# A change to a kernel

A Trainium2 kernel in Tile. Each change is traced through the code before it is run; then its result is given, and at the end why.

## The inputs

From the reference program:

~~~python
D_MODEL = 1024
BATCH = 1
SEQ = 128
DEPTH = 1
DEC_BATCH = 1
DEC_SEQ = 512
PAST_LEN = 128
GRID_W = 64
HEAD_DIM = 64
A_HEADS = 8
A_KV_HEADS = 2
B_HEADS = 8
A_WIDTH = A_HEADS * HEAD_DIM
A_KV_WIDTH = A_KV_HEADS * HEAD_DIM
B_WIDTH = B_HEADS * HEAD_DIM
D_FF = 4 * D_MODEL
WIN_H = 8
WIN_W = 16
Q_BLOCK = 128
ROPE_BASE = 10000.0
ROPE_PAIRS = HEAD_DIM // 4
RMS_EPS = 1e-6
N_MOD = 6
IN_SPLITS = (A_WIDTH, A_KV_WIDTH, A_KV_WIDTH, B_WIDTH, B_WIDTH, B_WIDTH, D_MODEL, D_MODEL)
IN_WIDTH = sum(IN_SPLITS)
SPLIT_POINTS = tuple(int(i) for i in np.cumsum(IN_SPLITS)[:-1])
NEG_INF = -1e30
kernel_name = 'hybrid_dit_gqa_natten_prefix_step'
_drawn_inputs = setup_inputs
def setup_inputs(seed: int = 0) -> dict:
    key = jax.random.key(seed)
    ks = jax.random.split(key, 24)
    nrm = jax.random.normal
    f32 = jnp.float32
    d = D_MODEL
    return {
        'x_prompt': nrm(ks[0], (BATCH, SEQ, d), f32),
        'x_sample': nrm(ks[1], (DEC_BATCH, DEC_SEQ, d), f32),
        'cache_a_k': nrm(ks[2], (DEC_BATCH, DEPTH, PAST_LEN, A_KV_HEADS, HEAD_DIM), f32),
        'cache_a_v': nrm(ks[3], (DEC_BATCH, DEPTH, PAST_LEN, A_KV_HEADS, HEAD_DIM), f32),
        'cache_b_k': nrm(ks[4], (DEC_BATCH, DEPTH, PAST_LEN, B_HEADS, HEAD_DIM), f32),
        'cache_b_v': nrm(ks[5], (DEC_BATCH, DEPTH, PAST_LEN, B_HEADS, HEAD_DIM), f32),
        'c': nrm(ks[6], (DEC_BATCH, d), f32),
        'c_ctx': nrm(ks[7], (d,), f32),
        'w_mod': nrm(ks[8], (DEPTH, d, N_MOD * d), f32) * (0.5 * d ** -0.5),
        'b_mod': nrm(ks[9], (DEPTH, N_MOD * d), f32) * 0.01,
        'norm1_g': 1.0 + 0.01 * nrm(ks[10], (DEPTH, d), f32),
        'norm2_g': 1.0 + 0.01 * nrm(ks[11], (DEPTH, d), f32),
        'w_in': nrm(ks[12], (DEPTH, d, IN_WIDTH), f32) * d ** -0.5,
        'q_norm_g': 1.0 + 0.01 * nrm(ks[13], (DEPTH, HEAD_DIM), f32),
        'k_norm_g': 1.0 + 0.01 * nrm(ks[14], (DEPTH, HEAD_DIM), f32),
        'nat_bias': nrm(ks[15], (DEPTH, B_HEADS, 2 * WIN_H - 1, 2 * WIN_W - 1), f32) * 0.1,
        'w_br_a': nrm(ks[16], (DEPTH, A_WIDTH, d), f32) * A_WIDTH ** -0.5,
        'w_br_b': nrm(ks[17], (DEPTH, B_WIDTH, d), f32) * B_WIDTH ** -0.5,
        'w_out': nrm(ks[18], (DEPTH, d, d), f32) * d ** -0.5,
        'w_mlp_in': nrm(ks[19], (DEPTH, d, D_FF), f32) * d ** -0.5,
        'w_mlp_out': nrm(ks[20], (DEPTH, D_FF, d), f32) * D_FF ** -0.5,
        'final_norm_g': 1.0 + 0.01 * nrm(ks[21], (d,), f32),
    }
def setup_inputs(seed=0):
    import zlib
    import numpy as np
    out = dict(_drawn_inputs(seed))
    spreads = {}
    factors = {'cache_a_k': 8.0,
     'cache_a_v': 8.0,
     'cache_b_k': 5.364,
     'cache_b_v': 4.339,
     'b_mod': 3.775,
     'norm1_g': 6.096,
     'norm2_g': 8.0,
     'q_norm_g': 8.0,
     'k_norm_g': 5.818,
     'nat_bias': 8.0,
     'final_norm_g': 5.519}
    for name, (base, spread) in spreads.items():
        noise = np.random.default_rng([zlib.crc32(name.encode()), seed]).standard_normal(out[name].shape)
        drawn = base * np.exp(spread * noise) if base else spread * noise
        out[name] = __import__('jax').numpy.asarray(drawn.astype(out[name].dtype))
    for name, factor in factors.items():
        out[name] = (out[name] * factor).astype(out[name].dtype)
    return out
~~~

## The kernel

This version passes the check below. Parts that the changes do not touch are left out, as marked.

~~~python
import math
from contextlib import ExitStack
import numpy as np
import concourse.bass as bass
import concourse.tile as tile
from concourse import mybir
from concourse._compat import with_exitstack
F32 = mybir.dt.float32
F32R = mybir.dt.float32r
AF = mybir.ActivationFunctionType
OP = mybir.AluOpType
AX = mybir.AxisListType
P = 128
NT = 640
HT = 320
KT = 8
# ... lines 17 to 38 left out
Q0P = 0
RL = 1
OU = 1800
MG = 2
W2P = 2
WARM = 37
NMS = 9
WAH = (5, 6)
NST = 3
NB = 4
NU = 6
BLKPOOL = (("A12", "A22"), ())
# ... lines 51 to 56 stand in the diff
def trunk_layer(ctx: ExitStack, tc: tile.TileContext, xT, small_in, wmodA, wmodB, tabs, cacheK, cacheV, bias,
                w_in, w_br, w_out, w1, w2, yT, akT, avT, bkT, bvT):
    nc = tc.nc
    PE, ACT, DVE = nc.tensor, nc.scalar, nc.vector
    MISC = nc.gpsimd
    DQ = (nc.gpsimd, nc.sync, nc.scalar)
    cst = ctx.enter_context(tc.tile_pool(name="cst", bufs=1))
    sp = ctx.enter_context(tc.tile_pool(name="sp", bufs=1))
    wp = ctx.enter_context(tc.tile_pool(name="wp", bufs=1))
    hp_ = ctx.enter_context(tc.tile_pool(name="hp", bufs=1))
    banks = ExitStack()
    ctx.callback(banks.close)
    BANKS = {"pp": {"g": 2, "s": 3, "t": 2, "o": 1}, "pa": {"S": 2, "t": 2, "o": 1, "g": 1}}
    psum = {}
    def open_banks(kind, name):
        banks.close()
        psum["p"] = banks.enter_context(tc.tile_pool(name=name, bufs=1, space=bass.MemoryType.PSUM, reuse_waits="tile"))
# ... lines 74 to 76 left out
    ctx.callback(phase.close)
    cur = {}
    def open_phase(name, nu):
        phase.close()
        cur["p"] = phase.enter_context(tc.tile_pool(name=name, bufs=1, reuse_waits="tile"))
# ... lines 82 to 89 left out
    def v_tile(name):
        return cur["v"].tile([P, NT], F32R, tag="v", bufs=16, name=name)
    def tt_tile(name):
        return cur["p"].tile([P, NT], F32R, tag="tt", bufs=12, name=name)
# ... lines 94 to 110 left out
    p0 = open_phase("p0", 13)
# ... lines 112 to 122 left out
    DVE.tensor_scalar(qg, qk_g[:, 0:1], 0.125, None, op0=OP.mult)
    MS, W0S = {}, {}
    def mod_load(f):
        MS[f] = []
        for q in range(2):
            st = p0.tile([P, 1024], F32, tag="ms", bufs=NMS, name="ms")
            nc.sync.dma_start(st, wmodA[f, :, q * 1024:(q + 1) * 1024])
            MS[f].append(st)
    def w0_load(q):
        for n in FIRST:
            W0S[n, q] = p0.tile([P, 256], F32, tag="ws", bufs=6, name="ws")
            nc.sync.dma_start(W0S[n, q], w_in[n][:, q * 256:(q + 1) * 256])
    xs = []
    def x_load(f):
        x = u(f"x{f}")
        nc.sync.dma_start(x, xT[:, f, :])
        xs.append(x)
# ... lines 140 to 145 left out
    dr = ctx.enter_context(tc.tile_pool(name="dr", bufs=1, space=bass.MemoryType.DRAM))
    silu = dr.tile([2, KT, P], F32, name="silu")
    b1 = cst.tile([P, 48], F32, name="b1")
    DVE.tensor_scalar(b1, bm, 1.0, None, op0=OP.add)
# ... lines 150 to 159 left out
        ACT.activation(rstd[:, sl], p[:, :n], AF.Ln, bias=eps)
        ACT.activation(rstd[:, sl], rstd[:, sl], AF.Exp, scale=-0.5)
    def w_order():
        for n in AFILL:
            yield ("in", n), w_in[n]
        for n in BFILL:
            yield ("in", n), w_in[n]
        for n in range(KT):
            for key, src in ((("in", 18 + n), w_in[18 + n]), (("in", 26 + n), w_in[26 + n]), (("br", n), w_br[n])):
                if key[0] == "br" or key[1] not in GATES:
                    yield key, src
        for n in range(KT):
# ... lines 172 to 179 stand in the diff
        todo = later if todo is None else todo
        n = len(todo)
        for f in todo[:n]:
            f()
        del todo[:n]
    class Weights:
        def __init__(self):
            self.order = list(w_order())
            self.pos = {k: i for i, (k, _) in enumerate(self.order)}
            self.st, self.t = {}, {}
            self.nd = self.nc = self.live = self.busy = 0
            self.extra = False
        def feed(self):
            while self.nd < len(self.order) and self.busy < NST:
                key, src = self.order[self.nd]
                self.st[key] = st = wp.tile([P, KT, P], F32, tag="st", bufs=NST, name="wst")
                nc.sync.dma_start(st, src.rearrange("p (k n) -> p k n", k=KT))
                self.busy += 1
                self.nd += 1
        def conv(self):
            self.feed()
            key = self.order[self.nc][0]
            self.busy -= 1
            st = self.st.pop(key)
# ... lines 204 to 209 left out
            for ks in (slice(0, 4), slice(4, KT)) if key[0] == "in" else (slice(0, KT),):
                ACT.activation(hi[:, ks], st[:, ks], AF.Copy)
            if key in WPOOLSET:
                for ks in (slice(0, 4), slice(4, KT)) if key[0] == "in" else (slice(0, KT),):
                    nc.gpsimd.tensor_sub(lo[:, ks], st[:, ks], r32(hi[:, ks]))
# ... lines 215 to 218 left out
        def get(self, *key):
            i = self.pos[key]
            while self.nc <= i:
                self.conv()
            return self.t.pop(i)
        def done(self, *key):
            if key in EXTRA:
                self.extra = False
            else:
                self.live -= 2
            self.ahead()
        def ahead(self):
            while self.nc < len(self.order):
                key = self.order[self.nc][0]
# ... lines 233 to 237 left out
            if OPS:
                OPS[0].ahead()
    OPS = []
    WPOOLSET = {("in", n) for n in AFILL + BFILL} | {("out", n) for n in range(WPO, KT)} | {("w1", n) for n in range(WP1)}
    EXTRA = {("out", 4), ("w1", 0)}
    W = Weights()
    def gemm_k(ps, w, x, h, k, xk, first, last):
# ... lines 245 to 247 left out
        PE.matmul(ps, wh[:, k], xh[:, sl], start=first, stop=False)
        PE.matmul(ps, wh[:, k], xl[:, sl], start=False, stop=False)
        PE.matmul(ps, wl[:, k], xh[:, sl], start=False, stop=last)
    def gemm(ps, w, x, h, ks=range(KT)):
        ks = list(ks)
        for i, k in enumerate(ks):
            gemm_k(ps, w, x, h, k, i if len(ks) < KT else k, i == 0, i == len(ks) - 1)
    def split(dst, src, sl=slice(None)):
        ACT.activation(dst[0][:, sl], src[:, sl], AF.Copy)
        DVE.tensor_sub(dst[1][:, sl], src[:, sl], r32(dst[0][:, sl]))
    SEGS = {0: ((slice(0, P), 0), (slice(P, HT), 1)), 1: ((slice(HT, NT), 1),),
            2: ((slice(0, P), 0), (slice(P, NT), 1))}
    def modulate(todo, rstd, h, between=None):
        todo = [(dst, x, s, sh, u("xm")) for dst, x, s, sh in todo]
        for dst, x, s, sh, t in todo:
            for sl, g in SEGS[h]:
                DVE.scalar_tensor_tensor(t[:, sl], x[:, sl], s[:, g:g + 1], rstd[:, sl], op0=OP.mult, op1=OP.mult)
        if between:
            between()
        for dst, x, s, sh, t in todo:
            for sl, g in SEGS[h]:
                ACT.activation(dst[0][:, sl], t[:, sl], AF.Identity, bias=sh[:, g:g + 1])
        for dst, x, s, sh, t in todo:
            for sl, g in SEGS[h]:
                DVE.scalar_tensor_tensor(dst[1][:, sl], t[:, sl], sh[:, g:g + 1], r32(dst[0][:, sl]),
                                         op0=OP.add, op1=OP.subtract)
    mean = [ps_s() for _ in HALVES]
    pm = [ps_o(), ps_t()]
    W0 = [tuple(p0.tile([P, KT, P], F32R, tag="w0", bufs=6, name="w0") for _ in "hl") for _ in FIRST]
    b0 = [f() for f in (ps_s, ps_s, ps_s, ps_t, ps_g, ps_g)]
    acc0 = [(b0[2 * i][:, :HT], b0[2 * i + 1][:, :HT]) for i in range(3)]
    H1, rows, ss, xm, rstd = [], {}, {}, {}, u("rstd")
    def warm(n):
        for _ in range(n):
# ... lines 282 to 287 left out
    def mod_rows(f):
        rows[f] = p0.tile([P, 256], F32, tag="mrow", bufs=2, name="mrow")
        ACT.activation(rows[f], pm[f % 2][:, :256], AF.Copy)
    def mod_cols(f):
# ... lines 292 to 295 left out
        DVE.tensor_scalar(sh, p[:, 256:258], bm[:, f:f + 1], None, op0=OP.add)
        DVE.tensor_scalar(s, p[:, 258:260], b1[:, 8 + f:9 + f], gn[:, 0, f:f + 1], op0=OP.add, op1=OP.mult)
        ss[f] = sh, s
    def h_scaled(f):
        xm[f] = u("xm")
        for sl, g in SEGS[2]:
            DVE.scalar_tensor_tensor(xm[f][:, sl], xs[f][:, sl], ss[f][1][:, g:g + 1], rstd[:, sl],
                                     op0=OP.mult, op1=OP.mult)
    def h_hi(f):
        H1.append(h_pair(f"h{f}"))
        for sl, g in SEGS[2]:
            ACT.activation(H1[f][0][:, sl], xm[f][:, sl], AF.Identity, bias=ss[f][0][:, g:g + 1])
    def h_lo(f):
        for sl, g in SEGS[2]:
            DVE.scalar_tensor_tensor(H1[f][1][:, sl], xm[f][:, sl], ss[f][0][:, g:g + 1], r32(H1[f][0][:, sl]),
                                     op0=OP.add, op1=OP.subtract)
# ... lines 312 to 316 left out
    def w0_conv(q):
        for i, n in enumerate(FIRST):
            ks = slice(2 * q, 2 * q + 2)
            st = W0S[n, q].rearrange("p (k n) -> p k n", k=2)
            ACT.activation(W0[i][0][:, ks], st, AF.Copy)
            nc.gpsimd.tensor_sub(W0[i][1][:, ks], st, r32(W0[i][0][:, ks]))
    with tc.manual_schedule(engines={e.engine for e in (PE, ACT, DVE, nc.gpsimd, nc.sync)}):
# ... lines 324 to 330 left out
        DVE.tensor_scalar(sc_e, sc_e, 1.0, None, op0=OP.add)
        DVE.reciprocal(sc_e, sc_e)
        DVE.tensor_mul(sc_e, sc_e, cc)
        DVE.tensor_scalar(b1, bm, 1.0, None, op0=OP.add)
        warm(WARM)
        sq = []
        for f in range(KT):
            sq.append(u("sq"))
# ... lines 339 to 341 left out
        for h in range(2):
            PE.matmul(mean[h][:, :HT], ones, sq[KT - 2][:, HALVES[h]], start=True, stop=False)
        for h in range(2):
            PE.matmul(mean[h][:, :HT], ones, sq[KT - 1][:, HALVES[h]], start=False, stop=True)
        for h, sl in enumerate(HALVES):
            ACT.activation(rstd[:, sl], mean[h][:, :HT], AF.Ln, bias=eps)
# ... lines 348 to 362 left out
        for f in range(KT - 1):
# ... lines 364 to 386 left out
            if f in WAH:
                W.conv()
# ... lines 389 to 409 left out
    def qk_squares(src, buf=None):
        sq = (buf or rf)("qsq")
        ACT.activation(sq[:, :HT], src, AF.Square)
        return sq
    def qk_scale(raw, g, h, sq, bank=ps_x, src=None, buf=None):
        sl = HALVES[h]
        src = raw[:, sl] if src is None else src
        pt = bank()
        PE.matmul(pt[:, :HT], blk, sq[:, :HT], start=True, stop=True)
        rs = (buf or rf)("qrs")
        ACT.activation(rs[:, :HT], pt[:, :HT], AF.Ln, bias=eps)
        ACT.activation(rs[:, :HT], rs[:, :HT], AF.Exp, scale=-0.5)
        DVE.scalar_tensor_tensor(raw[:, sl], src, g, rs[:, :HT], op0=OP.mult, op1=OP.mult)
    def rope(raw, eng=DVE, eng2=None, buf=None):
        lat = raw[:, P:NT]
# ... lines 425 to 429 left out
    def half(e):
        return slice(64 * e, 64 * e + 64)
    def q_part(qs, e, sl, src):
        ACT.activation(qs[half(e), sl], src[half(e)], AF.Copy, scale=0.125)
        DVE.scalar_tensor_tensor(qs[half(1 - e), sl], src[half(e)], 0.125, r32(qs[half(e), sl]),
                                 op0=OP.mult, op1=OP.subtract)
    def qa_part(qs, e, raw, eng):
        ACT.activation(qs[half(e)], raw[half(e)], AF.Copy)
        eng.tensor_sub(qs[half(1 - e)], raw[half(e)], r32(qs[half(e)]))
# ... lines 439 to 456 left out
    def v_stack(raw, cvp, bank=ps_x):
        v = kp.tile([P, 6 * 256], F32R, tag="V", bufs=2, name="vst")
        def piece(*parts):
            for t0, n in parts:
                if t0 == 5:
                    s = cvp
                else:
                    s = bank()
                    for j in range(n):
                        PE.transpose(s[:, j * P:(j + 1) * P], raw[:, (t0 + j) * P:(t0 + j + 1) * P], ident)
# ... lines 467 to 500 left out
    class HeadA:
# ... lines 502 to 521 left out
        def T(self, t):
# ... lines 523 to 543 left out
    class HeadB:
# ... lines 545 to 570 left out
        def T(self, gi):
# ... lines 572 to 597 left out
    class CtxPair:
# ... lines 599 to 602 left out
        def S(self, _):
            j = self.j
            if self.mixer == "a":
                qs, ks = AQ[j], (AK[j // 2],) * 2
            else:
                qs, ks = BQS[j], BK[j]
# ... lines 609 to 622 left out
        def T(self, _):
# ... lines 624 to 637 left out
    AQ, BQS, BK, BV = {}, {}, {}, {}
    after = []
# ... lines 640 to 648 left out
    def fill_tile(n, F):
# ... lines 650 to 655 left out
        raw = qs = None
        for h in range(2):
# ... lines 658 to 672 left out
            else:
                if h == 0:
                    raw = kr_tile() if kind == "bk" else o_tile("raw")
# ... lines 676 to 706 left out
        else:
            DQ[QG].dma_start(spill[GATES.index(n)], raw)
    class Filler:
        def __init__(self):
            self.todo = list(AFILL + BFILL)
# ... lines 712 to 714 left out
            self.posts = []
        def flush(self, n=4):
            for _ in range(min(n, len(self.posts))):
                self.posts.pop(0)()
        def step(self):
            while True:
                if self.cur is None:
                    if not self.todo or not (self.allowed or self.todo[0] in GATES):
                        return None
                    if self.todo[0] not in GATES:
                        self.allowed -= 1
                    self.cur = fill_tile(self.todo.pop(0), self)
# ... lines 727 to 730 left out
        def spend(self, ns):
            self.debt += ns
            while self.debt > 0:
# ... lines 734 to 741 left out
        def half_end(self):
            while self.cur is not None and self.step():
                pass
        def until(self, what):
            while what not in ready:
                if self.cur is None and self.posts:
                    self.flush()
                elif self.step() is None:
                    assert self.posts, what
                    self.flush()
    F = Filler()
    pe_order = ctx.enter_context(ExitStack())
    pass
    qraw, vraw = (o_tile("raw") for _ in range(2))
# ... lines 756 to 768 left out
    AK = k_stack(k_split(kraw, NT + P), 1, NT + P, (DQ[1],) * 2)
    AQ[0] = [qs_tile() for _ in range(2)]
# ... lines 771 to 784 left out
    def attention(units):
        prev = pend = None
        for cur_u in units + [None]:
            if isinstance(cur_u, HeadB) and "S" in psum["n"]:
# ... lines 789 to 791 left out
                while after:
                    after.pop(0)()
                open_banks("pp", "pb")
            if cur_u is not None:
# ... lines 796 to 798 left out
                elif isinstance(cur_u, HeadB) and BO[cur_u.j] is None:
                    BO[cur_u.j] = o_tile(f"bo{cur_u.j}")
                    F.allowed += 3
                i = units.index(cur_u)
                for x in units[i:i + 2]:
# ... lines 804 to 806 left out
            for i in range(steps):
                t, new = 0, None
                todo, after[:] = list(after), []
# ... lines 810 to 812 left out
                F.spend(max(0, STEP[psum["kind"]] - t - (520 if tail else 0) - (470 if pend else 0) - 500 * len(todo)))
                if tail:
                    _, new = prev.T(i)
                if pend is not None:
                    pend()
                for f in todo:
# ... lines 819 to 823 left out
        while after:
            after.pop(0)()
    todo = []
    for j in range(4):
        todo += [HeadA(2 * j), HeadA(2 * j + 1), CtxPair("a", j)]
    for j in range(4):
        todo += [HeadB(2 * j), HeadB(2 * j + 1), CtxPair("b", j)]
    attention(todo)
    pe_order.close()
    open_phase("late", NU)
    v_pool = ExitStack()
    ctx.callback(v_pool.close)
    cur["v"] = v_pool.enter_context(tc.tile_pool(name="v", bufs=1, side="right", reuse_waits="tile"))
    mod_pool = ExitStack()
    ctx.callback(mod_pool.close)
    dp = mod_pool.enter_context(tc.tile_pool(name="mods", bufs=1, reuse_waits="tile"))
    parts = cst.tile([P, 2, 32, 2], F32, name="parts")
    mods = parts[:, 0]
# ... lines 842 to 844 left out
    def mods_done(n0, n1):
        m = mods[:, n0:n1]
        DVE.tensor_add(m, parts[:, 0, n0:n1], parts[:, 1, n0:n1])
# ... lines 848 to 852 left out
    def late_mods():
        cb = [tt_tile("cb") for _ in range(4)]
# ... lines 855 to 858 left out
        for n in MODS:
            st = dp.tile([P, 1024], F32, tag="ms", bufs=3, name="wmt")
            MISC.dma_start(st, wmodB[n])
            for q in range(2):
                for i in range(2):
                    t = dp.tile([P, 512], F32, tag="mt", bufs=2, name="mt")
                    DVE.scalar_tensor_tensor(t, st[:, q * 512:(q + 1) * 512], 1.0, r32(cb[2 * q + i][:, :512]), op0=OP.mult,
                                             op1=OP.mult, accum_out=parts[:, q, n, i:i + 1])
                if q == 0:
                    yield
            if n in (7, 31):
                mods_done(n - 7, n + 1)
            elif 16 <= n < 24 and n % MG == MG - 1:
                mods_done(n - 8 - MG + 1, n - 8 + 1)
                mods_done(n - MG + 1, n + 1)
            yield
    lm = late_mods()
    lm_n = [0, 0]
    def mod_step(n=1):
        for _ in range(min(n, 64 - lm_n[0])):
            next(lm)
            lm_n[0] += 1
    def mod_pace(used, pe=3220):
        lm_n[1] = min(lm_n[1] + pe - used, 4000)
        while lm_n[1] > 0 and lm_n[0] < 64:
            mod_step()
            lm_n[1] -= MCOST
    def mod(chunk, f):
        return mods[:, 8 * chunk + f]
    def sigmoid(ps, s=None):
        s = s or u("sg")
        ACT.activation(s[:, :HT], ps, AF.Exp, scale=-1.0)
        ACT.activation(s[:, :HT], s[:, :HT], AF.Ln, bias=1.0)
        ACT.activation(s[:, :HT], s[:, :HT], AF.Exp, scale=-1.0)
        return s
    class Units:
        n = 0
        def ps(self):
            self.n += 1
            return (ps_g, ps_s, ps_t, ps_s, ps_g, ps_s, ps_t)[self.n % 7]()[:, :HT]
    un = Units()
    manual = ExitStack()
    ctx.callback(manual.close)
    if MAN:
        manual.enter_context(tc.manual_schedule(engines={(DVE.engine, ACT.engine, PE.engine)[i] for i in MAN}))
    AOS, BOS = [], []
    for j in range(4):
        for src, dst in ((AO[j], AOS), (BO[j], BOS)):
            d = (tt_tile("osh"), o_tile("osl", F32R))
            split(d, src)
            dst.append(d)
    M = []
    for n in range(KT):
        wa, wb = (None if g in GATES else W.get("in", g) for g in (18 + n, 26 + n))
        wr = W.get("br", n)
        m = (v_tile("mh"), v_tile("ml"))
        sg = {}
        for i, w in enumerate((wa, wb)):
            for h in range(2):
                if w is None:
                    s = u("sg")
                    MISC.dma_start(s[:, :HT], spill[GATES.index(18 + 8 * i + n)][:, HALVES[h]])
                    sg[i, h] = sigmoid(s[:, :HT], s)
# ... lines 922 to 925 left out
                mod_pace(650)
            if w is not None:
                W.done()
        for h in range(2):
            sl = HALVES[h]
            for i, src in enumerate((AOS, BOS)):
                ps = un.ps()
                gemm(ps, wr, src, h, range(4 * i, 4 * i + 4))
                DVE.tensor_mul(sg[i, h][:, :HT], ps, sg[i, h][:, :HT])
            DVE.tensor_add(sg[0, h][:, :HT], sg[0, h][:, :HT], sg[1, h][:, :HT])
            ACT.activation(m[0][:, sl], sg[0, h][:, :HT], AF.Copy)
            DVE.tensor_sub(m[1][:, sl], sg[0, h][:, :HT], r32(m[0][:, sl]))
            mod_pace(2600 if n < KT - 1 else 5000)
        W.done()
        M.append(m)
    mod_step(16 - lm_n[0])
    def order(n, tail):
        a = [(i, h) for i in range(n - tail) for h in range(2)]
        return a + [(i, h) for h in range(2) for i in range(n - tail, n)]
    side = []
    def unit(w, x, h):
        ps = un.ps()
        flush_later()
        for k in range(KT):
            gemm_k(ps, w, x, h, k, k, k == 0, k == KT - 1)
            if k == 3 and side:
                side.pop(0)()
        if side:
            side.pop(0)()
        return ps
    def units(todo, x, late):
        bank = [un.ps() for _ in todo]
        for ks in (range(late), range(late, KT)):
            for ps, (w, h) in zip(bank, todo):
                for k in ks:
                    gemm_k(ps, w, x, h, k, k, k == 0, k == KT - 1)
                if side:
                    side.pop(0)()
        return bank
    def add_gated(n, ps, h, chunk):
        off = HALVES[h].start
        for sl, g in SEGS[h]:
            DVE.scalar_tensor_tensor(X1[n][:, sl], ps[:, sl.start - off:sl.stop - off], mod(chunk, n)[:, g:g + 1],
                                     X1[n][:, sl], op0=OP.mult, op1=OP.add)
# ... lines 970 to 972 left out
    def norm2(fs, h):
        mod_step(16 + 4 * (fs.stop + -fs.stop % MG) - lm_n[0])
        modulate([(H2[f], X1[f], mod(2, f), mod(1, f)) for f in fs], rstd2, h)
    X1 = {}
    acc2, rstd2 = u("acc2"), u("rstd2")
    H2 = [h_pair(f"hh{f}") for f in range(KT)]
    Wt = {}
    for n, h in order(KT, 4):
        if n not in Wt:
            Wt[n] = W.get("out", n)
            X1[n] = o_tile(f"x1_{n}")
            nc.sync.dma_start(X1[n], xT[:, n, :])
        ps = unit(Wt[n], M, h)
        if h:
            W.done("out", n)
        add_gated(n, ps, h, 0)
        sq = sq_add(acc2, X1[n], n, HALVES[h])
        if n < KT - 4 or h == 0 and n < KT - 1:
            mod_pace(OU)
        elif n == KT - 1:
            side += norm_pieces(acc2, sq, rstd2, h, lambda fs, h=h: norm2(fs, h))
# ... lines 994 to 997 left out
    def relu2(dst, src, h):
        r, sl = u("rl"), HALVES[h]
        ACT.activation(r[:, :HT], src, AF.Relu)
        if RL:
            ACT.activation(r[:, :HT], r[:, :HT], AF.Square)
            ACT.activation(dst[0][:, sl], r[:, :HT], AF.Copy)
        else:
            ACT.activation(dst[0][:, sl], r[:, :HT], AF.Square)
        def rest():
            if not RL:
                DVE.tensor_mul(r[:, :HT], r[:, :HT], r[:, :HT])
# ... lines 1009 to 1015 stand in the diff
        def cut(dst, src, sl0, sl1):
# ... lines 1017 to 1022 stand in the diff
            raw[2] = u("t12")
            DVE.tensor_sub(raw[2][:, L0], raw[0][:, L1], raw[0][:, L0])
            cut((T[0][k], T[0][k]), raw[2][:, L0], L0, L1)
        def p1():
            DVE.tensor_sub(raw[2][:, L1], raw[1][:, L1], raw[2][:, L0])
            cut((T[1][k], T[1][k]), raw[2][:, L1], L0, L1)
# ... lines 1029 to 1073 stand in the diff
                    yield 2, c, n, o
    SEQ = list(products())
    class Operands:
        def __init__(self):
            self.st = {}
            self.loads = []
            for l, c, n, o in SEQ:
                k = (l, c, n, "A" if o in ("A11", "A12") else "B")
                if k not in self.loads:
                    self.loads.append(k)
            self.t = {}
            self.nl = self.nc = 0
            self.busy = {"A": 0, "B": 0}
        def src(self, l, c, n, e):
            return (w1[8 * c + 2 * n + e] if l == 1 else w2[c, 2 * n + e]).rearrange("p (k n) -> p k n", k=KT)
        def feed(self):
            while self.nl < len(self.loads):
                l, c, n, x = self.loads[self.nl]
                if x == "A":
                    if W.nd < len(W.order) or W.busy + self.busy["A"] >= NST:
# ... lines 1094 to 1102 stand in the diff
                    nc.gpsimd.dma_start(t[:, 0:4], self.src(l, c, n, 0)[:, 0:4], accum_op=OP.add)
                self.busy[x] += 1
                self.nl += 1
        def free(self, *k):
            del self.st[k]
            self.busy[k[3]] -= 1
        def conv(self):
            self.feed()
            l, c, n, o = SEQ[self.nc]
            k = (l, c, n, "A" if o in ("A11", "A12") else "B")
            t = self.st[k]
            t = t[:, 0:4] if o in ("A11", "S3", "S2", "S4") else t[:, 4:8]
# ... lines 1115 to 1117 left out
            if o in ("S3", "S2", "A22"):
                e, half = {"S3": (1, 1), "S2": (0, 1), "A22": (1, 0)}[o]
                nc.gpsimd.dma_start(t, self.src(l, c, n, e)[:, 4 * half:4 * half + 4], accum_op=OP.add)
            elif o in ("A12", "S4"):
                self.free(*k)
            self.t[SEQ[self.nc]] = w
            W.live += 1
            self.nc += 1
            self.feed()
        def ahead(self):
            self.feed()
            while self.nc < len(SEQ) and W.live < 6 and (SEQ[self.nc][0], *SEQ[self.nc][1:3],
                                                         "A" if SEQ[self.nc][3] in ("A11", "A12") else "B") in self.st:
                self.conv()
        def get(self, x):
# ... lines 1133 to 1161 stand in the diff
        def get(self):
            if not self.spare:
                t = u("tp")
                self.spare += [t[:, L0], t[:, L1]]
            return self.spare.pop(0)
    class Pair:
        pass
    tp1, tp2 = Temps(), Temps()
    pairs, HID, OPD = {}, {}, {}
    XOF = {"A11": "B11", "A12": "B21", "S3": "T3", "S2": "T2", "A22": "T4", "S1": "T1", "S4": "N22"}
    XN = {"A11": natural(0, L0), "A12": natural(4, L0), "S3": formed(3), "S2": formed(2), "A22": natural(0, L1),
# ... lines 1173 to 1179 stand in the diff
            HID[c, b] = m.tile([P, 4, HT], F32, tag=f"hid{b}", bufs=1, name=f"hid{b}")
        return HID[c, b]
    def operand(c, name, ks=slice(0, 4)):
        t, src = opd(c, name), hid_raw(c, {"B11": 11, "B21": 21, "T4": 21, "N22": 22}.get(name, 12))[:, ks]
        hi, lo = t[:, ks], t[:, 4 + ks.start:4 + ks.stop]
        if name == "N22":
            ACT.activation(hi, src, AF.Copy, scale=-1.0)
            DVE.scalar_tensor_tensor(lo, src, -1.0, r32(hi), op0=OP.mult, op1=OP.subtract)
        else:
            ACT.activation(hi, src, AF.Copy)
            DVE.tensor_sub(lo, src, r32(hi))
    def t_raw(c, name, ks=slice(0, 4)):
        b11, b12, b21, b22 = (hid_raw(c, b)[:, ks] for b in (11, 12, 21, 22))
        if name == "T3":
            DVE.tensor_sub(b12, b22, b12)
        elif name == "T2":
            DVE.tensor_add(b12, b12, b11)
        elif name == "T4":
            DVE.tensor_sub(b21, b21, b12)
        else:
            DVE.tensor_sub(b12, b22, b12)
    def relu2r(dst, src):
        ACT.activation(dst, src, AF.Relu)
        ACT.activation(dst, dst, AF.Square)
    def layer1(c, n, o, b, p):
        if o == "A11":
            p.pv, p.w, p.x = tp1.get(), tp1.get(), tp2.get()
            ACT.activation(p.pv, b, AF.Copy)
        if o == "A12":
            relu2r(hid_raw(c, 11)[:, n], b)
        if o in ("A11", "S3") and hasattr(p, "bA11") and hasattr(p, "bS3"):
# ... lines 1211 to 1213 left out
        if o == "S2":
            DVE.tensor_add(p.x, p.x, b)
            relu2r(hid_raw(c, 21)[:, n], p.x)
        if o == "S1":
            DVE.tensor_sub(p.w, b, p.w)
            relu2r(hid_raw(c, 22)[:, n], p.w)
        if o == "S4":
            DVE.tensor_sub(p.pv, p.pv, b)
            relu2r(hid_raw(c, 12)[:, n], p.pv)
    def gate_half(i, src, h, g=None):
        g = (mods if g is None else g)[:, 24 + i]
        off = HALVES[h].start
        for sl, j in SEGS[h]:
            DVE.scalar_tensor_tensor(X1[i][:, sl], src[:, sl.start - off:sl.stop - off], g[:, j:j + 1],
                                     X1[i][:, sl], op0=OP.mult, op1=OP.add)
    nrm = {0: [], 1: []}
    def done_half(i, h):
        x, first_, last_ = X1[i][:, HALVES[h]], not nrm[h], len(nrm[h]) == KT - 1
        if first_:
            nrm[h].append(tt_tile("acc3"))
        else:
            nrm[h].append(None)
        acc = r32(nrm[h][0][:, L0])
        q = acc if first_ else r32(tt_tile("sq3")[:, L0])
# ... lines 1238 to 1241 left out
        if last_:
            rs = r32(tt_tile("rstd3")[:, L0])
# ... lines 1244 to 1253 left out
            side.extend([lambda: None] * (0 if h else LAG3) + [norm] + [lambda f=f: final(f) for f in range(KT)])
    WS = [None] * 4
    def fold(n):
        for h in range(2):
            gate_half(2 * n + 1, WS[n], h, neg)
    def layer2(c, n, o, b, p):
        if c < 3:
            if o == "A11":
                WS[n] = tp1.get()
                ACT.activation(WS[n], b, AF.Copy)
                gate_half(2 * n, b, 1)
            elif o == "S3":
                DVE.tensor_add(WS[n], WS[n], b)
            else:
                e, h = {"A12": (0, 0), "A22": (1, 0), "S2": (1, 0), "S1": (1, 1), "S4": (0, 1)}[o]
                gate_half(2 * n + e, b, h, neg if o == "S4" else None)
            return
        if o == "A11":
            p.pv = tp1.get()
            ACT.activation(p.pv, b, AF.Copy)
            gate_half(2 * n, b, 1)
        if o == "A12":
# ... lines 1276 to 1278 left out
            DVE.tensor_add(p.pv, p.pv, b)
        if o == "A22":
            p.x = tp2.get()
            DVE.tensor_sub(p.x, b, p.pv)
            gate_half(2 * n + 1, p.pv, 1, neg)
        if o == "S2":
            DVE.tensor_add(p.x, p.x, b)
            gate_half(2 * n + 1, p.x, 0)
            done_half(2 * n + 1, 0)
        if o == "S1":
            gate_half(2 * n + 1, b, 1)
            done_half(2 * n + 1, 1)
# ... lines 1291 to 1296 stand in the diff
        w = OPS[0].get(x)
        if l == 1:
            xk = XN[o]
        else:
            s = opd(c, XOF[o])
            xk = lambda k, s=s: (s[:, k], s[:, 4 + k])
        p = pairs.setdefault((l, c, n), Pair())
        whole = {"A12": "A11", "S1": "S2", "S4": "S2"}.get(o)
        b = getattr(p, "b" + whole) if whole else bank()
        setattr(p, "b" + o, b)
        for k in range(4):
            xh, xl = xk(k)
            PE.matmul(b, w[:, k], xh, start=not whole and k == 0, stop=False, skip_group_check=True)
            PE.matmul(b, w[:, k], xl, start=False, stop=False, skip_group_check=True)
            PE.matmul(b, w[:, 4 + k], xh, start=False, stop=o not in ("A11", "S2", "S1") and k == 3, skip_group_check=True)
        (layer1 if l == 1 else layer2)(c, n, o, b, p)
# ... lines 1313 to 1319 stand in the diff
        if l == 2:
            if (o, n) == ("A11", 2):
                operand(c, "T3")
                t_raw(c, "T2")
                t_raw(c, "T4")
            if (o, n) == ("A11", 3):
                operand(c, "T4")
            if (o, n) == ("A12", 3):
                operand(c, "T2")
                t_raw(c, "T1")
            if (o, n) == ("S3", 3):
                operand(c, "T1")
            if (o, n) == ("S2", 3):
                operand(c, "N22")
        OPS[0].ahead()
        if side:
            side.pop(0)()
    while side:
        side.pop(0)()
def _tiles(w, n0, n1):
    K = w.shape[0]
    w = w[:, n0:n1].reshape(K // P, P, (n1 - n0) // P, P)
    return np.ascontiguousarray(w.transpose(2, 1, 0, 3)).reshape((n1 - n0) // P, P, K)
def _rope_tables():
    t = np.arange(512)
    col, row = t // 8, t % 8
    inv = (10000.0 ** (-np.arange(16, dtype=np.float64) / 16))
    ang = np.zeros((P, 512))
    sgn = np.zeros((P, 1))
    for p in range(P):
# ... lines 1350 to 1353 left out
def _bias_index():
# ... lines 1355 to 1364 left out
    return np.concatenate([z, block(16, 0, 48), z, block(48, 32, 32), z, block(0, 0, 32)], axis=1)
def _host(i):
    a = {k: np.asarray(v) for k, v in i.items()}
    f = np.float32
    x = np.concatenate([a["x_prompt"][0], a["x_sample"][0].reshape(8, 64, 1024).transpose(1, 0, 2).reshape(512, 1024)])
    feat = lambda t: np.ascontiguousarray(t.T.reshape(KT, P, -1).transpose(1, 0, 2))
    cvec = np.stack([a["c_ctx"], a["c"][0]])
    wm = a["w_mod"][0]
    sh = _tiles(wm, 0, 1024).reshape(8, P, 8, P)
    sc = _tiles(wm, 1024, 2048).reshape(8, P, 8, P)
    wmodA = np.concatenate([sh, sc], axis=3).reshape(8, P, 2048)
    wmodB = np.ascontiguousarray(wm[:, 2048:].T).reshape(32, P, 1024)
    col = lambda v: np.ascontiguousarray(v.reshape(-1, P).T)
    gains = np.stack([col(a["norm1_g"][0]), col(a["norm2_g"][0]), col(a["final_norm_g"])], axis=1)
    qkg = np.stack([np.tile(a["q_norm_g"][0], 2), np.tile(a["k_norm_g"][0], 2)], axis=1)
    con = np.zeros((P, 2 * P + 2), f)
    con[:, 0:P] = np.eye(P)
    con[0:64, P:P + 64] = 1.0 / 64
    con[64:P, P + 64:2 * P] = 1.0 / 64
    for r in range(2):
        con[r::32, 2 * P + r % 2] = 1.0
    small = np.concatenate([feat(cvec).reshape(P, 16), con, col(a["b_mod"][0]), gains.reshape(P, 24), qkg], axis=1)
    keys = np.concatenate([a["cache_a_k"][0, 0].reshape(P, P), a["cache_b_k"][0, 0].reshape(P, 512)], axis=1)
    cacheK = np.ascontiguousarray(keys.T.reshape(5, P, P).transpose(1, 0, 2)).reshape(P, NT)
    cacheV = np.concatenate([a["cache_a_v"][0, 0].reshape(P, P), a["cache_b_v"][0, 0].reshape(P, 512)], axis=1)
    nb = a["nat_bias"][0].reshape(8, 15 * 31)
    nb = np.concatenate([nb, np.tile(np.array([[-1e30, 0.0]], f), (8, 1))], axis=1)
# ... lines 1392 to 1398 stand in the diff
        w1=_tiles(a["w_mlp_in"][0], 0, 4096), w2=np.stack([_tiles(w2[c], 0, 1024) for c in range(4)]),
    )
    return {k: np.ascontiguousarray(v) for k, v in arrays.items()}
_OUTS = dict(yT=(P, KT, NT), akT=(P, P), avT=(P, P), bkT=(4, P, P), bvT=(4, P, P))
def kernel(**inputs):
    import concourse.bacc as _bacc
    from concourse.bass_utils import run_bass_kernel_spmd as _run
    nc = _bacc.Bacc("TRN2", target_bir_lowering=False, num_devices=1, dynamic_dma_scratch_size=8192)
    arrays = _host(inputs)
    args = [nc.dram_tensor(k, v.shape, mybir.dt.from_np(v.dtype), kind="ExternalInput").ap() for k, v in arrays.items()]
    args += [nc.dram_tensor(k, s, F32, kind="ExternalOutput").ap() for k, s in _OUTS.items()]
    with tile.TileContext(nc) as tc:
# ... lines 1411 to 1413 left out
    y = o["yT"].transpose(2, 1, 0).reshape(NT, 1024)
    yp = np.ascontiguousarray(y[:P])[None]
    ys = np.ascontiguousarray(y[P:].reshape(64, 8, 1024).transpose(1, 0, 2)).reshape(1, 512, 1024)
    ak = np.ascontiguousarray(o["akT"].T).reshape(1, 1, P, 2, 64)
    av = np.ascontiguousarray(o["avT"].T).reshape(1, 1, P, 2, 64)
    bk = np.ascontiguousarray(o["bkT"].transpose(2, 0, 1)).reshape(1, 1, P, 8, 64)
    bv = np.ascontiguousarray(o["bvT"].transpose(2, 0, 1)).reshape(1, 1, P, 8, 64)
    return yp, ys, ak, av, bk, bv
~~~

## The check

Each version is built for the chip and then run in the instruction-level simulator with its race detector on. The run must end, and the outputs must be finite and agree with the reference within bounds. A version can fail by a data race, a semaphore race, a deadlock, NaN or inf, wrong values, a read of memory that it has not written, or a refusal by the build. The simulator fills memory that was never written with NaN and refuses most reads of bytes that still belong to an earlier tile. Tile gives a tile its slot at its first write; tiles of one tag take their slots in the order in which the code first writes them, while other ready work may be reordered; a deadlock over slots is found when the kernel is built.

## Change 1, to the kernel above

~~~diff
--- before.py
+++ after.py
@@ -51,6 +51,8 @@
 AUTO = 1
 LAG3 = 5
 SQP = 0
+TP = 4
+TQ = 2
 FINP = ()
 HALVES = (slice(0, HT), slice(HT, NT))
 @with_exitstack
@@ -172,8 +174,6 @@
             yield ("out", n), w_out[n]
         for n in range(KT):
             yield ("w1", n), w1[n]
-        for n in range(KT):
-            yield ("w2", n), w2[0, n]
     later = []
     posts = []
     def flush_later(todo=None):
@@ -1009,7 +1009,7 @@
             DVE.tensor_sub(dst[1][:, sl], r[:, :HT], r32(dst[0][:, sl]))
         flush_later(posts)
         posts.append(rest)
-    T = [[tt_tile(f"t{i}_{k}") for k in range(4)] for i in range(1, 4)]
+    T = [{}, {}, {}]
     L0, L1 = slice(0, HT), slice(HT, NT)
     def t_pieces(k):
         raw = {}
@@ -1017,6 +1017,10 @@
             ACT.activation(dst[0][:, sl0], src, AF.Copy)
             later.append(lambda: DVE.tensor_sub(dst[1][:, sl1], src, r32(dst[0][:, sl0])))
         def p0():
+            if k == 2:
+                mod_step(64 - lm_n[0])
+            for i in range(3):
+                T[i][k] = tt_tile(f"t{i + 1}_{k}")
             for i in range(2):
                 raw[i] = u("hr")
                 DVE.tensor_add(raw[i], r32(H2[k + 4 * i][0]), r32(H2[k + 4 * i][1]))
@@ -1029,45 +1033,29 @@
         def p2():
             DVE.tensor_sub(raw[0][:, L0], raw[1][:, L1], raw[0][:, L1])
             cut((T[2][k], T[2][k]), raw[0][:, L0], L0, L1)
+        def p2b():
+            t4[k] = tp2.get()
+            DVE.tensor_sub(t4[k], raw[1][:, L0], raw[2][:, L1])
         def p3():
-            DVE.tensor_sub(raw[0][:, L1], raw[1][:, L0], raw[2][:, L1])
-            cut(H2[k], raw[0][:, L1], L1, L1)
+            cut(H2[k], t4[k], L1, L1)
             for t in H2[k + 4]:
                 ACT.activation(t[:, L1], r32(t[:, L1]), AF.Copy, scale=-1.0)
-        return [p0, p1, p2, p3]
+        return [p0, p1, p2, p2b, p3]
     def natural(k0, sl):
         return lambda k: (H2[k0 + k][0][:, sl], H2[k0 + k][1][:, sl])
     def formed(i):
         return lambda k: (T[i - 1][k][:, L0], T[i - 1][k][:, L1])
-    hid = [(v_tile("hidh"), v_tile("hidl")) for _ in range(KT)]
-    Wt = {}
-    for n in range(3):
-        Wt[n] = W.get("w1", n)
-    first = units([(Wt[n], 0) for n in range(3)], H2, 6)
-    for n, h in [(i, h) for h in range(2) for i in range(4)] + [(i, h) for i in range(4, KT) for h in range(2)]:
-        if n not in Wt:
-            Wt[n] = W.get("w1", n)
-        ps = first.pop(0) if first else unit(Wt[n], H2, h)
-        if h:
-            W.done("w1", n)
-        relu2(hid[n], ps, h)
-        flush_later(posts)
-        if not side:
-            mod_pace(1600)
-    mod_step(64 - lm_n[0])
-    mod_pool.close()
-    bp = ctx.enter_context(tc.tile_pool(name="pairs", bufs=1, reuse_waits="tile"))
-    side += [q for k in range(4) for p in t_pieces(k) for q in (p, lambda: None)]
     FIRST1 = [("A11", 0), ("A22", 0), ("S3", 0), ("S3", 1), ("A22", 1), ("A12", 0), ("A11", 1), ("S2", 0), ("A12", 1),
               ("S1", 0), ("S2", 1), ("S3", 2), ("S4", 0), ("A22", 2), ("S1", 1), ("A11", 2), ("S4", 1), ("A12", 2),
               ("S2", 2), ("S3", 3), ("S1", 2), ("A22", 3), ("A11", 3), ("S4", 2), ("A12", 3), ("S2", 3)]
+    FIRST0 = [("A11", 0), ("A11", 1), ("A12", 0), ("A12", 1), ("A11", 2), ("A11", 3), ("A12", 2), ("A12", 3)]
     FIRST2 = [("A11", 0), ("S1", 3, 1), ("A11", 1), ("S4", 3, 1), ("A12", 0), ("A12", 1),
               ("A11", 2), ("A11", 3), ("A12", 2), ("A12", 3)]
     def products():
-        for c in range(1, 4):
-            for o, n in FIRST1:
+        for c in range(4):
+            for o, n in FIRST1 if c else ():
                 yield 1, c, n, o
-            for x in FIRST2:
+            for x in FIRST2 if c else FIRST0:
                 yield (1 if len(x) > 2 else 2), c, x[1], x[0]
             for o in ("S3", "A22", "S2", "S1", "S4"):
                 for n in range(4):
@@ -1094,9 +1082,9 @@
                         return
                     t = wp.tile([P, KT, P], F32, tag="st", bufs=NST, name="wst")
                 else:
-                    if self.busy["B"] >= NB:
+                    if not bp or self.busy["B"] >= NB:
                         return
-                    t = bp.tile([P, KT, P], F32, tag="sb", bufs=NB, name="wsb")
+                    t = bp[0].tile([P, KT, P], F32, tag="sb", bufs=NB, name="wsb")
                 nc.sync.dma_start(t, self.src(l, c, n, x == "B"))
                 self.st[l, c, n, x] = t
                 if x == "B":
@@ -1133,29 +1121,9 @@
             while x not in self.t:
                 self.conv()
             return self.t.pop(x)
-    OPS.append(Operands())
-    Wt = {n: W.get("w2", n) for n in range(2)}
-    first = units([(Wt[n], 0) for n in range(2)], hid, 6)
-    for n, h in [(0, 0), (1, 0), (0, 1), (1, 1)] + order(KT, 0)[4:]:
-        if n not in Wt:
-            Wt[n] = W.get("w2", n)
-        ps = first.pop(0) if first else unit(Wt[n], hid, h)
-        if h:
-            W.done("w2", n)
-        add_gated(n, ps, h, 3)
-    while side:
-        side.pop(0)()
-    flush_later()
-    if AUTO:
-        manual.close()
-    v_pool.close()
-    m = ctx.enter_context(tc.tile_pool(name="ops", bufs=1, side="right", reuse_waits="tile"))
-    banks.close()
-    pp8 = ctx.enter_context(tc.tile_pool(name="pp8", bufs=1, space=bass.MemoryType.PSUM, reuse_waits="tile"))
-    neg = parts[:, 1]
-    DVE.tensor_scalar(neg[:, 24:32], mods[:, 24:32], -1.0, None, op0=OP.mult)
+    bp, pp8 = [], []
     def bank():
-        return pp8.tile([P, 512], F32, tag="b", bufs=8, name="b")[:, :HT]
+        return pp8[0].tile([P, 512], F32, tag="b", bufs=8, name="b")[:, :HT]
     class Temps:
         def __init__(self):
             self.spare = []
@@ -1173,7 +1141,8 @@
           "S1": formed(1), "S4": natural(4, L1)}
     def opd(c, name):
         if (c, name) not in OPD:
-            OPD[c, name] = m.tile([P, 8, HT], F32R, tag="op", bufs=3, name="op")
+            OPD[c, name] = (bp[0].tile([P, 8, HT], F32R, tag="op3", bufs=1, name="op") if len(OPD) % 3 == 2 else
+                            m.tile([P, 8, HT], F32R, tag="op", bufs=2, name="op"))
         return OPD[c, name]
     def hid_raw(c, b):
         if (c, b) not in HID:
@@ -1291,6 +1260,47 @@
         if o == "S4":
             gate_half(2 * n, b, 1, neg)
             done_half(2 * n, 1)
+    OPS.append(Operands())
+    if AUTO:
+        manual.close()
+    v_pool.close()
+    m = ctx.enter_context(tc.tile_pool(name="ops", bufs=1, side="right", reuse_waits="tile"))
+    neg = parts[:, 1]
+    def pairs_pool():
+        mod_pool.close()
+        bp.append(ctx.enter_context(tc.tile_pool(name="pairs", bufs=1, reuse_waits="tile")))
+        DVE.tensor_scalar(neg[:, 24:32], mods[:, 24:32], -1.0, None, op0=OP.mult)
+        OPS[0].feed()
+    t4 = {}
+    side += [q for k in range(4) for p in t_pieces(k)[:TP] for q in (p, lambda: None)[:TQ]]
+    Wt = {}
+    for n in range(3):
+        Wt[n] = W.get("w1", n)
+    first = units([(Wt[n], 0) for n in range(3)], H2, 6)
+    todo = [(i, h) for h in range(2) for i in range(4)] + [(4, 0), (4, 1), (5, 0), (5, 1), (6, 0), (7, 0), (6, 1), (7, 1)]
+    for n, h in todo:
+        if n not in Wt:
+            Wt[n] = W.get("w1", n)
+        ps = first.pop(0) if first else unit(Wt[n], H2, h)
+        if h:
+            W.done("w1", n)
+        e, i = n % 2, n // 2
+        relu2r(hid_raw(0, ((11, 12), (21, 22))[e][h])[:, i], ps)
+        mod_pace(1600)
+        if (n, h) == (3, 1):
+            mod_step(64 - lm_n[0])
+            pairs_pool()
+        if i > 1:
+            ks = slice(0, 3) if i == 2 else slice(3, 4)
+            if h == 0:
+                operand(0, ("B11", "B21")[e], ks)
+            elif e:
+                t_raw(0, "T3", ks)
+    while side:
+        side.pop(0)()
+    banks.close()
+    pp8.append(ctx.enter_context(tc.tile_pool(name="pp8", bufs=1, space=bass.MemoryType.PSUM, reuse_waits="tile")))
+    side += [p for k in range(4) for p in t_pieces(k)[TP:]]
     OPS[0].ahead()
     for x in SEQ:
         l, c, n, o = x
@@ -1313,7 +1323,7 @@
         W.live -= 1
         if l == 1 and o in ("A12", "S2") and n > 1:
             operand(c, "B11" if o == "A12" else "B21", slice(0, 3) if n == 2 else slice(3, 4))
-        if l == 1 and c > 1 and o == "S2":
+        if l == 1 and o == "S2":
             fold(n)
         if l == 1 and o == "S4" and n > 1:
             t_raw(c, "T3", slice(0, 3) if n == 2 else slice(3, 4))
@@ -1392,7 +1402,7 @@
     bias = nb[:, _bias_index()]
     wbr = np.concatenate([_tiles(a["w_br_a"][0], 0, 1024), _tiles(a["w_br_b"][0], 0, 1024)], axis=2)
     w2 = a["w_mlp_out"][0].reshape(4, 1024, 1024)
-    w2 = np.concatenate([w2[:1], w2[1:].reshape(3, 4, 2, P, 1024).transpose(0, 2, 1, 3, 4).reshape(3, 1024, 1024)])
+    w2 = w2.reshape(4, 4, 2, P, 1024).transpose(0, 2, 1, 3, 4).reshape(4, 1024, 1024)
     arrays = dict(
         xT=feat(x), small_in=small, wmodA=wmodA, wmodB=wmodB, tabs=_rope_tables(), cacheK=cacheK, cacheV=cacheV, bias=bias,
         w_in=_tiles(a["w_in"][0], 0, 4352), w_br=wbr, w_out=_tiles(a["w_out"][0], 0, 1024),
~~~

### Trace

**Step 1. Diff inventory.**
- `TP = 4`, `TQ = 2` are new constants.
- `w_order` loses the `w2` tiles of chunk 0.
- `T` becomes three dicts, and its tiles of tag `tt` (12 slots) are now requested in `p0`.
- `p2b` is new and puts T4 in `t4[k]`, a half of a `tp` tile. `p3` reads `t4[k]` and rewrites `H2[k]` half 1.
- `hid` in pool `v`, both old chunk 0 loops, and the calls `flush_later(posts)` and `flush_later()` go away.
- `FIRST0` and `range(4)` bring layer 2 of chunk 0 into `SEQ`.
- `bp` and `pp8` become lists. Tag `op` drops to 2 slots, and `op3` (1 slot) moves to pool `pairs`.
- A new layer 1 loop for chunk 0 writes `hid_raw(0, ..)`. `pairs_pool` opens in mid-loop and `pp8` opens after it.
- `fold` runs for c = 1 too. `w2` is permuted on the host for all four chunks.

**Step 2. Space.** Do the right-side pools fit? Old `v` is 16 x 2560 = 40960 bytes. New `ops` is four `hid` tags of 5120 plus 2 x 10240, which is 40960. `pairs` is 4 x 4096 + 10240 = 26624. The old final state was 51200 + 16384 = 67584, and the new one is 40960 + 26624 = 67584. The sums are equal.

**Step 3. Operand slots.** Indices in `OPD` run B11 0, B21 1, T3 2, T4 3, T2 4, T1 5, N22 6. Index 2 is the first to use `bp[0]`, and it is requested at ("A11", 2) of layer 2, long after `pairs_pool` ran at (3, 1). Index 3 reuses the slot of index 0, 4 that of 1, and 5 that of 2, the same modulo-3 reuse as with three `op` slots.

**Step 4. Hidden values of chunk 0.** Tile n = 5 gives e = 1, i = 2, so h = 0 writes `hid21[:, 2]` and then `operand(0, "B21", 0:3)`, whose three inputs came from n = 1, 3, 5. At h = 1, `t_raw(0, "T3", 0:3)` needs hid12 of n = 0, 2, 4 and hid22 of n = 1, 3, 5, all written. In the tail the order (6,0), (7,0), (6,1), (7,1) does the same for index 3. The permuted `w2` pairs even tiles with hid11/12 and odd ones with hid21/22. That agrees.

**Step 5. Accumulators and fold.** Layer 2 of c = 0 enters the `c < 3` branch: A11 writes `WS[n]`, S3 adds, and `fold(n)` at S2 of c = 1 consumes it. `neg` is filled in `pairs_pool` after `mod_step(64 - lm_n[0])`. The new condition matches the new producer.

**Step 6. T slots against `cb`.** Four `cb` and twelve T tiles share 12 slots. k = 0 and 1 take six. k = 2 could need one of the `cb` slots, and `mod_step(64 - lm_n[0])` at (3, 1) of the new loop puts the last `cb` read before it; the same call at the head of that `p0` finds no step left. This closes.

**Step 7. Life of `t4`.** The second `t_pieces(k)[TP:]` builds a fresh `raw = {}`, but `p3` uses only `t4[k]` and `H2`. The four values occupy two `tp` tiles out of `NU = 6`. `raw` takes three more and `WS` later two. The `p3` reads are traced after the first four products, so the slots become free again. Rewriting half 1 of H2 is correctly after the plain products that read the original.

**Step 8. Who executes what `cut` defers?** `cut` issues only the high part and then does `later.append(lambda: DVE.tensor_sub(dst[1][:, sl1], src, ...))`. The low part exists only once `flush_later()` runs. Printed calls on `later` remain in `unit`, before its products; `relu2` flushes `posts` and is no longer called here. The old code ended its second phase with `while side` followed by `flush_later()`. The new code keeps `while side` but has no flush after it, and the `SEQ` loop calls `PE.matmul` directly, not `unit`.

**Step 9. `p3` by hand.** Four `p3` closures are popped after ("A11",0), ("A11",1), ("A12",0), ("A12",1) of c = 0. Each writes T4's high part to `H2[k][0][:, L1]` and queues the subtraction. No printed line drains that queue afterwards. Layer 1 of c = 1 then does "A22" with `natural(0, L1)`: high part of T4, but low part still belonging to the former H2 values. These bytes are finite and wrong on every schedule. The error has the size of the F32R rounding residue, which the three-product scheme exists to remove.

**Step 10. Are the T low parts drained?** Without earlier side entries, the 32 new entries match the pops: `units` pops 2 x 3 = 6, and 13 `unit` calls pop 26. Each `unit` flushes first. The last `unit` starts after 30 pops. `p2` of k = 3 has index 28, so it would just be covered.

But `side` is not shown empty at this point. `side += norm_pieces(acc2, sq, rstd2, h, ...)` runs for (7, 1) of the `out` loop as its last printed act. The old `w1` loop tested `if not side: mod_pace(1600)` before any T piece had been appended. Such a test matters only if norm entries outlast the six pops of `units`. The body of `norm_pieces` and lines 994 to 997 are left out, so the count m is inferred, not printed.

**Step 11. Following m leftovers.** Entry j of the T pieces is popped as number j + m. With m >= 2, `p2` of k = 3 (28 + m >= 30) runs in or after the last `unit`, past its flush. With m = 7, its `p0` (24 + 7 = 31) is there too, so all three low parts of k = 3 stay in the queue. `while side` runs the rest and nothing flushes.

`formed(3)` at ("S3", 0) of c = 1 then reads `T[2][3][:, L1]` as `xl` at k = 3. T tiles are fresh in tag `tt`; only `[:, L0]` of that one was written, by ACT. The read finds bytes unwritten in this tile, in a slot that an `osh` or `cb` tile used earlier. That is refused or NaN.

**Step 12. Other flush sites.** Could a left-out line drain the queue in time? The `SEQ` body is printed in full across listing and diff. Only three lines of `Operands.conv`, three of `layer1` and a few of `layer2` are hidden. The old code had an empty queue on entry and needed none there. A drain there is not shown.

**Step 13. Banks.** `banks.close()` comes after all `unit` outputs are traced, and `pp8` opens next. `bank()` first runs in the loop. No fault here.

**Step 14. Weighing.** Space, slots, hidden order and fold close. The deferred low parts do not: the terminal flush was removed while two producers remain beyond the last `unit`. If norm entries are left over, as the old guard implies, the first event is the read of the unwritten half of T at k = 3 in layer 1 of chunk 1. If there are none, the stale low part of H2 gives wrong finite values. The forecast is a read of unwritten tile data, with wrong values second.

Verdict before the run: it reads memory that it has not written, or goes out of bounds (chance of passing: 10 in 100).

### Result

The version read memory that it had not written, or went out of bounds.

~~~text
RuntimeError: Attempt to read data for sbuf tensor t3_3_6976 (id: 1120) accessed memory that's potentially conflicting with
  - cv_664 (line 397, id: 121)
  - cb_4052 (line 95, id: 718)
~~~

## Trying a fix

Step 11 found it: `t3_3_6976` (id 1120) is the k = 3 tile of `T[2]`; `cv_664` (id 121, line 397) and `cb_4052` (id 718, line 95) are earlier owners. Draining `later` after `while side` cures it. Step 9's `p3` slip needs a drain in the `SEQ` loop.

~~~diff
--- before.py
+++ after.py
@@ -1299,4 +1299,5 @@
     while side:
         side.pop(0)()
+    flush_later()
     banks.close()
     pp8.append(ctx.enter_context(tc.tile_pool(name="pp8", bufs=1, space=bass.MemoryType.PSUM, reuse_waits="tile")))
@@ -1345,4 +1346,5 @@
         if side:
             side.pop(0)()
+            flush_later()
     while side:
         side.pop(0)()
~~~

The first drain writes every T low half before `SEQ` starts. The second writes the T4 low parts after the first four products, before chunk 1 reads `natural(0, L1)`. No tile is added: `raw` holds three temporary tiles and `t4` two of the six, and all end early. The remaining risk is a fault in the pools, the staged weights or the chunk 0 arithmetic that the refused read hid; the printed lines show none. Chance of passing: 77 in 100.

The patched version passed the check.

The run confirms that the two drains together clear the refused read and that the build, the race detector and the values accept the version; the patched version was not run on a chip. The patch cures the fault, since the missing low halves now get their writer. It gives up no part of the change. No run tested the loop drain alone, so that hunk is justified by the code and not proven by a run.

## Why change 1 failed

The rule that decides, taken from the check, is that the simulator refuses most reads of bytes that still belong to an earlier tile. `cut` writes only the high half at once. Before the change, the `flush_later()` after `while side` guaranteed the low half, and nothing replaced it. The likely reader is the `xl` matmul of `("S3", 0)`. By the code a chip would multiply leftover bytes as T's low half and give wrong values (not run).

The trace in hindsight. Steps 8, 10 and 11 decided it. The result bears out that enough norm pieces were left over (m at least 2); step 10 had inferred this from `if not side`, with `norm_pieces` left out.

Step 12 is false in "Only three lines of `Operands.conv`, three of `layer1` and a few of `layer2` are hidden": `done_half`, which `layer2` calls in the loop, also hides four and ten lines.

Step 9's second fault, the stale `H2` low halves, is absent from the patched version, because its loop flush runs each of them right after its `p3`, the last one after the fourth product of chunk 0. The failing run stopped before it could show anything of that fault.

To carry over. When a change moves work that queues deferred writes, or replaces the loop that drained them, list every producer popped after the last drain and check for a flush before the first read of each deferred half.
